# A change to a kernel

A Trainium2 kernel in raw Bass. Each change is traced through the code before it is run; then its result is given, and at the end why.

## The inputs

From the reference program:

~~~python
D_MODEL = 1024
BATCH = 1
SEQ = 512
DEPTH = 1
CHUNK = 64
D_MIX = D_MODEL
D_GMLP = D_MIX // 2
GMLP_GROUPS = 4
GMLP_GROUP_DIM = D_GMLP // GMLP_GROUPS
GMLP_BLOCK = 128
D_SB = D_MIX - D_GMLP
SB_HEADS = 8
SB_HEAD_DIM = D_SB // SB_HEADS
SB_QBLOCK = 128
N_EXPERTS = 64
TOP_K = 8
N_GROUPS = 8
TOPK_GROUPS = 4
D_EXPERT = D_MODEL // 4
D_SHARED = D_EXPERT
ROUTED_SCALE = 2.5
EPS = 1e-6
D_IN = 2 * D_GMLP + 3 * D_SB
kernel_name = 'hybrid_gmlp_stickbreak_moe_block'
_drawn_inputs = setup_inputs
def setup_inputs(seed: int = 0) -> dict:
    key = jax.random.key(seed)
    ks = jax.random.split(key, 24)
    n = lambda k, shape, s: jax.random.normal(k, shape, jnp.float32) * s
    L, D, E, F = DEPTH, D_MODEL, N_EXPERTS, D_EXPERT
    return {
        'x': n(ks[0], (BATCH, SEQ, D), 1.0),
        'c': n(ks[1], (BATCH, D), 1.0),
        'w_ada': n(ks[2], (L, D, 6 * D), 0.5 * D ** -0.5),
        'b_ada': n(ks[3], (L, 6 * D), 0.02),
        'g_pre_mix': 1.0 + n(ks[4], (L, D), 0.02),
        'w_in': n(ks[5], (L, D, D_IN), D ** -0.5),
        'ln_sgu_g': 1.0 + n(ks[6], (L, D_GMLP), 0.02),
        'ln_sgu_b': n(ks[7], (L, D_GMLP), 0.02),
        'w_spatial': n(ks[8], (L, GMLP_GROUPS, GMLP_BLOCK, GMLP_BLOCK), GMLP_BLOCK ** -0.5),
        'b_spatial': 1.0 + n(ks[9], (L, GMLP_GROUPS, GMLP_BLOCK), 0.1),
        'g_branch': 1.0 + n(ks[10], (L, D_MIX), 0.02),
        'w_out': n(ks[11], (L, D_MIX, D), D_MIX ** -0.5),
        'g_post_mix': 1.0 + n(ks[12], (L, D), 0.02),
        'g_pre_ffn': 1.0 + n(ks[13], (L, D), 0.02),
        'w_router': n(ks[14], (L, D, E), D ** -0.5),
        'router_bias': n(ks[15], (L, E), 0.01),
        'w_gate': n(ks[16], (L, E, D, F), D ** -0.5),
        'w_up': n(ks[17], (L, E, D, F), D ** -0.5),
        'w_down': n(ks[18], (L, E, F, D), F ** -0.5),
        'ws_gate': n(ks[19], (L, D, D_SHARED), D ** -0.5),
        'ws_up': n(ks[20], (L, D, D_SHARED), D ** -0.5),
        'ws_down': n(ks[21], (L, D_SHARED, D), D_SHARED ** -0.5),
        'g_post_ffn': 1.0 + n(ks[22], (L, D), 0.02),
    }
def setup_inputs(seed=0):
    import zlib
    import numpy as np
    out = dict(_drawn_inputs(seed))
    spreads = {}
    factors = {'g_pre_mix': 3.143,
     'ln_sgu_g': 6.824,
     'ln_sgu_b': 7.047,
     'g_branch': 4.027,
     'g_post_mix': 3.784,
     'g_post_ffn': 8.0}
    for name, (base, spread) in spreads.items():
        noise = np.random.default_rng([zlib.crc32(name.encode()), seed]).standard_normal(out[name].shape)
        drawn = base * np.exp(spread * noise) if base else spread * noise
        out[name] = __import__('jax').numpy.asarray(drawn.astype(out[name].dtype))
    for name, factor in factors.items():
        out[name] = (out[name] * factor).astype(out[name].dtype)
    return out
~~~

## The kernel

This version passes the check below. Parts that the changes do not touch are left out, as marked.

~~~python
from contextlib import ExitStack
import concourse.bass as bass
from concourse import mybir
F32 = mybir.dt.float32
F32R = mybir.dt.float32r
BF16 = mybir.dt.bfloat16
I32 = mybir.dt.int32
ALU = mybir.AluOpType
ACT = mybir.ActivationFunctionType
AX_X = mybir.AxisListType.X
P = 128
D = 1024
T = 512
TT = T // P
KD = D // P
# ... lines 16 to 23 left out
E = 64
# ... lines 25 to 28 left out
F = 256
KF = F // P
# ... lines 31 to 35 left out
LASTE = 8
MID = E - LASTE
COLS = E + OVER + LASTE + 6
VC = 6
NO_ROW = TOPK * T
SLOTS = 2
DC = 512
def block_kernel(nc, x, c, w_ada, b_ada, g_pre_mix, w_in, ln_sgu_g, ln_sgu_b, w_spatial, b_spatial,
                 g_branch, w_out, g_post_mix, g_pre_ffn, w_router, router_bias, w_gate, w_up,
                 w_down, ws_gate, ws_up, ws_down, g_post_ffn, out):
    with ExitStack() as ctx:
        def sem(name):
            return ctx.enter_context(nc.semaphore(name))
# ... lines 49 to 52 left out
        raw = at("raw", [P, SLOTS, 2, 2048], F32, 0)
        rawd = at("rawd", [P, SLOTS, KF, D], F32, 32 * KB)
        wdlo = at("wdlo", [P, SLOTS, KF, D], F32R, 32 * KB)
        wdhi = [at("wdhi0", [P, KF, DC], F32R, 116 * KB), at("wdhi1", [P, KF, DC], F32R, 189 * KB + 512)]
        acth = at("acth", [P, KF, P], F32R, 185 * KB)
        actl = at("actl", [P, KF, P], F32R, 188 * KB + 512)
        whi = at("whi", [P, SLOTS, 2, 2048], F32R, 48 * KB)
        wlo = [at("wlo0", [P, 2, 2048], F32R, 96 * KB), at("wlo1", [P, 2, 2048], F32R, 80 * KB)]
        yr = [at(f"yr{r}", [P, TT, D], F32, (0, 48, 96, 16, 64, 80, 32, 112)[r] * KB) for r in range(TOPK)]
        ada = [at(f"ada{s}", [P, 2, D], F32, (0, 8, 136, 112, 120, 128)[s] * KB) for s in range(ADA_SLOTS)]
        sh_row = at("sh_row", [1, D], F32, 188 * KB)
        acc = at("acc", [P, 2, D], F32, 16 * KB)
        grow = at("grow", [P, D], F32, 24 * KB)
# ... lines 66 to 77 left out
        wohi = at("wohi", [P, KD, D], F32R, 48 * KB)
        wolo = at("wolo", [P, KD, D], F32R, 0)
# ... lines 80 to 83 left out
        wsd = at("wsd", [P, KF, D], F32, 40 * KB)
        ga1 = at("ga1", [P, D], F32, 136 * KB)
        a2 = at("a2", [P, D], F32, 140 * KB)
# ... lines 87 to 89 left out
        xs = at("xs", [P, TT, D], F32, 144 * KB)
# ... lines 91 to 93 left out
        o_sb = at("o_sb", [P, 2, D], F32, 32 * KB)
# ... lines 95 to 98 left out
        ysb = [at("ysb0", [P, D], F32, 132 * KB), at("ysb1", [P, D], F32, 112 * KB)]
        b2 = at("b2", [P, D], F32, 176 * KB)
        ga2 = at("ga2", [P, D], F32, 180 * KB)
        junk = at("junk", [P, D], F32, 184 * KB)
# ... lines 103 to 114 left out
        def small(name, shape, dt):
            n = 1
            for s in shape[1:]:
                n *= s
            n *= 2 if dt == BF16 else 4
            t = at(name, shape, dt, smalls[0])
            smalls[0] += -(-n // 32) * 32
            return t
        posb = small("posb", [P, TT, COLS], F32)
        vtab = small("vtab", [P, TT, COLS, VC], BF16)
# ... lines 125 to 136 left out
        iotab = small("iotab", [P, P], BF16)
        s_onehot = at("s_onehot", [P, TT, P], BF16, 186 * KB)
        sg = small("sg", [P, F], F32)
        act_s = small("act_s", [P, KF, P], F32)
        actt = at("actt", [P, KF, P], F32, 184 * KB)
        sht = at("sht", [P, 2, KF, P], F32, 116 * KB)
        ysh = [at(f"ysh{t}", [P, D], F32, (140, 172, 136, 176)[t] * KB) for t in range(TT)]
# ... lines 144 to 168 left out
        extb = small("extb", [E, 1], BF16)
        iot32 = small("iot32", [E, OVER], F32)
        iote = small("iote", [E, 1], F32)
        tmp32 = small("tmp32", [E, OVER], F32)
        selx = small("selx", [E, OVER], F32)
        jm = small("jm", [E, OVER], F32)
        nover = small("nover", [1, 1], I32)
        npair = small("npair", [1, 1], I32)
        eid = small("eid", [1, E + OVER], I32)
        elast = small("elast", [1, LASTE], I32)
        offs = small("offs", [P, OVER], F32)
        idxg = [small(f"idxg{s}", [P, 1], I32) for s in range(SLOTS)]
        idxs = [small(f"idxs{s}", [P, 1], I32) for s in range(SLOTS)]
        vcur = small("vcur", [P, TT, VC], BF16)
        destr = at("destr", [P, COLS], I32, 187 * KB)
        slotv = at("slotv", [P, 2, COLS], F32, 187 * KB + 512)
        assert base + smalls[0] <= nc.sbuf_usable_end, (base + smalls[0], nc.sbuf_usable_end)
        ps = ctx.enter_context(nc.psum_tensor("ps", [P, 8 * BANK], F32))
        def bank(b, n=1):
            return ps[:, b * BANK:(b + n) * BANK]
        h_rows = nc.dram_tensor("h_rows", [T, D], F32, kind="Internal").ap()
        y_rows = nc.dram_tensor("y_rows", [TOPK * T, D], F32, kind="Internal").ap()
        c_in = sem("c_in")
        x_in = [sem(f"x_in{t}") for t in range(TT)]
        vec_in = sem("vec_in")
        col_in = sem("col_in")
        win_first = [sem(f"win_first{s}") for s in range(2)]
# ... lines 196 to 269 left out
        cnt_mm = sem("cnt_mm")
        count_mm = sem("count_mm")
        ext_ok = sem("ext_ok")
        start_mm = sem("start_mm")
        selx_ok = sem("selx_ok")
        over_mm = sem("over_mm")
        over_ok = sem("over_ok")
        fill_step = sem("fill_step")
        fill_ok = sem("fill_ok")
        gu_in = [[sem(f"gu_in{s}_{half}") for half in range(2)] for s in range(SLOTS)]
        wd_in = [sem(f"wd_in{s}") for s in range(SLOTS)]
# ... lines 281 to 286 stand in the diff
        scatter_go = sem("scatter_go")
        read_go = sem("read_go")
        gathered = [sem(f"gathered{s}") for s in range(SLOTS)]
        ht_tr = sem("ht_tr")
        hthi_ok = sem("hthi_ok")
        htlo_ok = sem("htlo_ok")
        gu_mm = sem("gu_mm")
        silu_ok = sem("silu_ok")
        act_ok = sem("act_ok")
        at_tr = sem("at_tr")
        actt_ok = sem("actt_ok")
        acth_ok = sem("acth_ok")
        actl_ok = sem("actl_ok")
        wdhi_ok = sem("wdhi_ok")
        wdlo_ok = sem("wdlo_ok")
# ... lines 302 to 304 left out
        scattered = [sem(f"scattered{s}") for s in range(SLOTS)]
# ... lines 306 to 319 left out
        wd_v = w_down.rearrange("e (p k) n -> e p (k n)", k=KF)
# ... lines 321 to 323 left out
        ADA_SLOT = [0, 1, 2, 3, 4, 5, 0, 1] + [n % 2 for n in range(FIRST, 24)]
# ... lines 325 to 331 left out
        VV_BANK = [5, 6, 7, 3]
# ... lines 333 to 345 left out
        def after(i, s, d):
            n = s + d
            return i + n // 2, n % 2
        def num(i, s):
            return i * 2 + s
# ... lines 351 to 354 left out
        def pair_out(ac, A, ct):
# ... lines 356 to 359 left out
            A(mixhi[1][:, ct, :], bank(6), ACT.Copy, scale=gb[:, 4 + ct:5 + ct]).then_inc(o_ev, 1)
        block = ctx.enter_context(nc.Block())
        @block.sync
        def _(sp):
# ... lines 364 to 370 left out
            for n in range(4 * len(CHUNKS)):
# ... lines 372 to 385 left out
                sp.dma_start(ada[ADA_SLOT[n]][:, :, :], ada_v[:, 2 * q:2 * q + 2, CHUNKS[g] * D:(CHUNKS[g] + 1) * D])\
# ... lines 387 to 394 left out
            def load_one(e, s, m_):
                sp.dma_start(raw[:, s, m_, :], (wg_v, wu_v)[m_][bass.ds(e, 1)].rearrange("e p f -> p (e f)"))\
# ... lines 397 to 400 left out
            def load_down(e, s):
                sp.dma_start(rawd[:, s].rearrange("p k n -> p (k n)"), wd_v[bass.ds(e, 1)].rearrange("e p f -> p (e f)"))\
                  .then_inc(wd_in[s], 16)
# ... lines 404 to 420 left out
            def refill(i, s, e):
                b = num(*after(i, s, -2))
# ... lines 423 to 425 left out
            with sp.Fori(2, MID // 2) as i:
                for s in range(SLOTS):
                    refill(i, s, num(i, s))
            sp.wait_ge(fill_ok, 1)
            m = sp.value_load(npair[0:1, 0:1], min_val=0, max_val=OVER // 2)
            with sp.Fori(MID // 2, m + E // 2) as i:
                for s in range(SLOTS):
                    e = sp.value_load(eid[0:1, bass.ds(num(i, s), 1)], min_val=0, max_val=E - 1)
                    refill(i, s, e)
            def rank_done(r):
                pairs = (MID + r) // 2
                sp.wait_ge(scattered[r % 2], m * 16 + 16 * (pairs + 1))
                sp.sem_inc(read_go, 1)
# ... lines 439 to 443 left out
            sp.sem_inc(read_go, 1)
            read_rank(0)
            sp.wait_ge(gu_mm, m * 2 + (E - 1))
            sp.sem_inc(read_go, 1)
# ... lines 448 to 450 left out
            sp.sem_inc(read_go, 1)
            read_rank(3)
            sp.wait_ge(gu_mm, m * 2 + E)
            sp.sem_inc(read_go, 1)
# ... lines 455 to 459 left out
            sp.sem_inc(read_go, 1)
# ... lines 461 to 465 left out
            for t in range(TT):
                for hf in range(2):
                    cols = slice(hf * 512, (hf + 1) * 512)
                    sp.wait_ge(out_ok, 2 * t + hf + 1)
                    sp.dma_start(out[t * P:(t + 1) * P, cols], xs[:, t, cols]).then_inc(out_done, 16)
            sp.wait_ge(out_done, 16 * 2 * TT)
        @block.gpsimd
        def _(gp):
# ... lines 474 to 488 left out
            gp.iota(iotab[:, :], [[1, P]], base=0, channel_multiplier=0, allow_small_or_imprecise_dtypes=True)
            gp.iota(iot32[:, :], [[1, OVER]], base=0, channel_multiplier=0, allow_small_or_imprecise_dtypes=True)
            gp.iota(eid[:, 0:E], [[1, E]], base=0, channel_multiplier=0)
            gp.iota(elast[:, :], [[1, LASTE]], base=MID, channel_multiplier=0)
# ... lines 493 to 497 left out
            gp.sem_inc(const_ok, 1)
# ... lines 499 to 501 left out
            for i in range(1, PIECES + 1):
# ... lines 503 to 509 left out
                if i >= 1:
                    j = i - 1
                    gp.wait_ge(wphi_ok, j + 1)
                    gp.tensor_tensor(wplo[:, j % 2, KH // 2:], wraw[:, j % 2, KH // 2:],
                                     wphi[:, j % 2, KH // 2:].bitcast(F32), ALU.subtract).then_inc(wplo_pool, 1)
# ... lines 515 to 520 left out
            for j in range(2 * KD):
                gp.wait_ge(wohi_ok, j + 1)
                cols = slice((j % 2) * 512, (j % 2 + 1) * 512)
                gp.tensor_tensor(wolo[:, j // 2, cols], woraw[:, j % WO_RING], wohi[:, j // 2, cols].bitcast(F32),
                                 ALU.subtract).then_inc(wolo_ok, 1)
# ... lines 526 to 532 left out
            gp.dma_start(wsd[:, :, :], ws_down.rearrange("(p k) n -> p k n", k=KF)).then_inc(wsd_in, 16)
            gp.memset(posb[:, :, E:COLS], -1.0)
            then(gp.memset(vtab[:, :, :, :], 0.0))
            for t in range(TT):
                then(gp.iota(vtab[:, t, :, 0], [[0, COLS]], base=(TT - 1 - t) * P * TOPK, channel_multiplier=0,
                             allow_small_or_imprecise_dtypes=True))
                then(gp.iota(vtab[:, t, :, 1], [[0, COLS]], base=P * TOPK, channel_multiplier=-TOPK,
                             allow_small_or_imprecise_dtypes=True))
            gp.sem_inc(const_ok, 1)
            def gather(i, s):
                gp.wait_ge(idx_ok, num(i, s) + 1)
                if not (isinstance(i, int) and i == 0):
                    gp.wait_ge(ht_tr, num(i, s) - 1)
                gp.sem_inc(gather_go, 1)
                gp.indirect_dma_start(out=hg[s][:, :, :].rearrange("p k q -> p (k q)"), out_offset=None,
                                      in_=h_rows, in_offset=bass.IndirectOffsetOnAxis(ap=idxg[s][:, 0:1], axis=0),
                                      bounds_check=last_row, oob_is_err=False).then_inc(gathered[s], 16)
            def scatter(i, s):
                gp.wait_ge(y_ok, num(i, s) + 1)
                gp.wait_ge(idxs_ok, num(i, s) + 1)
                gp.sem_inc(scatter_go, 1)
# ... lines 554 to 563 stand in the diff
            gp.wait_ge(h2_out[0], 16 * TT // 2)
            gp.wait_ge(h2_out[1], 16 * TT // 2)
# ... lines 566 to 572 stand in the diff
            with gp.If(n > 0):
                with gp.Fori(0, n) as j:
                    e = gp.value_load(eid[0:1, bass.ds(j + MID, 1)], min_val=0, max_val=E - 1)
                    gp.tensor_tensor(posb[:, :, bass.ds(j + E, 1)].rearrange("p t b -> p (t b)"),
                                     posb[:, :, bass.ds(e, 1)].rearrange("p t b -> p (t b)"),
                                     offs[:, bass.ds(j, 1)].to_broadcast([P, TT]), ALU.add).then_inc(fill_step, 1)
                    gp.tensor_copy(vtab[:, :, bass.ds(j + E, 1), :].rearrange("p t b v -> p t (b v)"),
                                   vtab[:, :, bass.ds(e, 1), :].rearrange("p t b v -> p t (b v)")).then_inc(fill_step, 1)
            m = gp.value_load(npair[0:1, 0:1], min_val=0, max_val=OVER // 2)
            gp.tensor_copy(posb[:, :, bass.ds(m * 2 + E, LASTE)], posb[:, :, MID:E]).then_inc(fill_step, 1)
            gp.tensor_copy(vtab[:, :, bass.ds(m * 2 + E, LASTE), :].rearrange("p t b v -> p t (b v)"),
                           vtab[:, :, MID:E, :].rearrange("p t b v -> p t (b v)")).then_inc(fill_step, 1)
            gp.tensor_copy(eid[:, bass.ds(m * 2 + MID, LASTE)], elast[:, :]).then_inc(fill_step, 1)
# ... lines 586 to 598 stand in the diff
        @block.scalar
        def _(ac):
            A = nc.scalar.activation
            step = [0]
            def then(ins):
                step[0] += 1
                ins.then_inc(a_step, 1)
                ac.wait_ge(a_step, step[0])
            def load(dst, src):
                ac.dma_start(dst, src).then_inc(vec_in, 16)
            def load_row(dst, src):
                ac.dma_start(dst, src).then_inc(row_in, 16)
            load(bsc[:, :], b_ada[SC1 * D:(SC1 + 1) * D].rearrange("(p k) -> p k", k=KD))
            load(bsh[:, :], b_ada[SH1 * D:(SH1 + 1) * D].rearrange("(p k) -> p k", k=KD))
# ... lines 613 to 627 left out
            for t in range(TT):
                A(z1[:, t].rearrange("p k q -> p q k"), xs[:, t, :].rearrange("p (q k) -> p q k", k=KD),
                  ACT.Copy, scale=rs[:, ST_X, t:t + 1]).then_inc(z_ok, 1)
            def piece_high(i):
# ... lines 632 to 637 left out
                A(wphi[:, i % 2], wraw[:, i % 2], ACT.Copy).then_inc(wphi_ok, 1)
            ac.wait_ge(sh_mm, 4)
            A(sh_row[:, :], bank(5, 2)[0:1, :], ACT.Copy).then_inc(sh_ok, 1)
# ... lines 641 to 650 left out
            def evacuate(g):
                for m in range(4):
                    ac.wait_ge(proj_mm, 8 * g + 4 + m + 1)
                    src = bank(VV_BANK[m] if g == 4 else m)
                    if g == 0:
                        ins = A(v_sb[:, m, :], src, ACT.Gelu_apprx_tanh, accum_out=stat[:, ST_VS, m:m + 1])
                    elif g == 1:
                        ins = A(u_sb[:, m, :], src, ACT.Gelu_apprx_tanh)
                    elif g == 2:
                        ins = A(qt[:, m, :], src, ACT.Copy, scale=HD ** -0.5)
                    elif g == 3:
                        ins = A(kt[:, m, :], src, ACT.Copy)
                    else:
                        ins = A(vv[:, m, :], src, ACT.Copy)
                    ins.then_inc(proj_ev, 1)
            def gated_out(k):
                ac.wait_ge(og_tr, k + 1)
                A(mixhi[0][:, k, :], bank(4), ACT.Copy, scale=gb[:, k:k + 1]).then_inc(og_ev, 1)
# ... lines 669 to 673 left out
            load_row(ga1[:, :], b_ada[GA1 * D:(GA1 + 1) * D].partition_broadcast(P))
            load_row(a2[:, :], b_ada[SC2 * D:(SC2 + 1) * D].partition_broadcast(P))
            load_row(b2[:, :], b_ada[SH2 * D:(SH2 + 1) * D].partition_broadcast(P))
            load_row(ga2[:, :], b_ada[GA2 * D:(GA2 + 1) * D].partition_broadcast(P))
# ... lines 678 to 711 left out
            for h in range(HEADS + 1):
                if 1 <= h < HEADS:
                    weights_act(h)
                if h >= 1:
# ... lines 716 to 719 left out
                    A(at_sb[:, g % 2, :], ps[:, 3 * BANK:3 * BANK + 1280], ACT.Copy).then_inc(a_ok, 1)
                if h <= HEADS:
                    for n in ((0, 1) if h == 0 else (2,) if h == 1 else range(2 * h - 1, min(2 * h + 1, 2 * KD))):
                        ac.wait_ge(wo_in[n % WO_RING], 16 * (n // WO_RING + 1))
                        A(wohi[:, n // 2, (n % 2) * 512:(n % 2 + 1) * 512], woraw[:, n % WO_RING], ACT.Copy)\
# ... lines 725 to 734 left out
            def shared_evac(t):
# ... lines 736 to 740 left out
                A(sht[:, t % 2], bank(6)[:, 0:F].rearrange("p (k q) -> p k q", k=KF), ACT.Copy)\
                    .then_inc(sat_ev, 1)
            def shared_rows(t):
                ac.wait_ge(sdn_mm, t + 1)
                A(ysh[t][:, :], bank(4, 2), ACT.Copy).then_inc(sdn_ev, 1)
            def high(i, s, m_):
                ac.wait_ge(gu_in[s][m_], i * 16 + 16)
                if m_ == 0:
                    if not (isinstance(i, int) and i == 0):
                        ac.wait_ge(gu_mm, num(i, s) - 1)
                A(whi[:, s, m_, :], raw[:, s, m_, :], ACT.Copy).then_inc(hi_ok, 1)
            def branch_g(t):
# ... lines 753 to 759 left out
                A(o_sb[:, t % 2, :], bank(b0, 2), ACT.Copy, scale=rs[:, ST_G, t:t + 1]).then_inc(wo_a, 1)
# ... lines 761 to 766 left out
            def rows_out(t):
                ac.wait_ge(h2_tr, t + 1)
                A(h2t[:, :, t * P:(t + 1) * P], bank(H2_BANK[t], 2).rearrange("p (k q) -> p k q", k=KD), ACT.Copy)\
                    .then_inc(h2_ev, 1)
            def silu(i, s):
                ac.wait_ge(gu_mm, num(i, s) + 1)
                A(sg[:, :], bank(GU_BANK[s])[:, 0:F], ACT.Silu).then_inc(silu_ok, 1)
            def ht_high(i, s):
                ac.wait_ge(ht_tr, num(i, s) + 1)
                A(hthi[s][:, :, :], bank(0, 2).rearrange("p (k q) -> p k q", k=KD), ACT.Copy).then_inc(hthi_ok, 1)
            def act_rows(i, s):
                ac.wait_ge(at_tr, num(i, s) + 1)
                A(actt[:, :, :], bank(3)[:, 0:F].rearrange("p (k q) -> p k q", k=KF), ACT.Copy).then_inc(actt_ok, 1)
                A(acth[:, :, :], bank(3)[:, 0:F].rearrange("p (k q) -> p k q", k=KF), ACT.Copy).then_inc(acth_ok, 1)
            def y_out(i, s):
                ac.wait_ge(dn_mm, num(i, s) + 1)
                if not (isinstance(i, int) and i == 0):
                    ac.wait_ge(scattered[s], i * 16)
                A(ysb[s][:, :], bank(4, 2), ACT.Copy).then_inc(y_ok, 1)
            def down_load(i, s, e):
                ac.dma_start(rawd[:, s].rearrange("p k n -> p (k n)"), wd_v[bass.ds(e, 1)].rearrange("e p f -> p (e f)"))\
# ... lines 788 to 794 stand in the diff
                    down_load(*after(i, s, -1), num(*after(i, s, -1)) if e is None else e)
                ht_high(i, s)
                if late >= 2:
                    down_high(*after(i, s, -2))
                high(i, s, 0)
                if late >= 2:
                    act_rows(*after(i, s, -2))
                high(i, s, 1)
                silu(*after(i, s, -1))
            for t in range(TT):
                branch_g(t)
# ... lines 806 to 841 left out
            with ac.Fori(3, MID // 2) as i:
                for s in range(SLOTS):
                    step_act(i, s, 3)
            ac.wait_ge(fill_ok, 1)
            m = ac.value_load(npair[0:1, 0:1], min_val=0, max_val=OVER // 2)
            with ac.Fori(MID // 2, m + E // 2) as i:
                for s in range(SLOTS):
                    e = ac.value_load(eid[0:1, bass.ds(num(*after(i, s, -1)), 1)], min_val=0, max_val=E - 1)
                    step_act(i, s, 3, e)
            last = m + (E // 2 - 1)
            e = ac.value_load(eid[0:1, bass.ds(m * 2 + (E - 1), 1)], min_val=0, max_val=E - 1)
            y_out(m + (E // 2 - 2), 1)
            down_load(last, 1, e)
# ... lines 855 to 862 stand in the diff
            ac.wait_ge(root_set, 1)
            for t in range(TT):
                ac.wait_ge(ypart_mm, t + 1)
                A(junk[:, :], bank(Y_BANK[t], 2), ACT.Square, accum_out=stat[:, ST_S, t:t + 1]).then_inc(sumsq, 1)
                take_root(ST_S, t, t + 1)
        @block.tensor
        def _(pe):
            mm = pe.matmul
            def transpose(o, i):
                return pe.transpose(o, i, ident[:, :])
            pe.wait_ge(const_ok, 1)
# ... lines 874 to 877 left out
            def shift_row(n):
                _, q = ada_piece(n)
                pe.wait_ge(ada_in[ADA_SLOT[n]], 16 * ada_count(n))
                for r in range(2):
                    k = 2 * q + r
                    for hf in range(2):
                        ins = mm(bank(5 + hf)[0:1, :], sc_col[:, k:k + 1], ada[ADA_SLOT[n]][:, r, hf * 512:(hf + 1) * 512],
# ... lines 885 to 896 left out
            for k in range(KD):
                ins = mm(ps[:, MODC + KD + k:MODC + KD + k + 1], shifts[:, k, :], ones[0:1, 0:1],
# ... lines 899 to 901 left out
            cols = acc[:, 0, :].rearrange("p (q k) -> p k q", k=KD)
            for k in range(KD):
                ins = mm(ps[:, MODC + k:MODC + k + 1], cols[:, k, :], ones[:, 0:1], start=True, stop=True)
            ins.then_inc(mod_mm, 1)
            def modulation_row(ch):
# ... lines 907 to 909 left out
                for hf in range(2):
                    ins = mm(bank(6 + hf), ones[:, :], acc[:, ch % 2, hf * 512:(hf + 1) * 512],
                             start=True, stop=True)
                ins.then_inc(mod_mm, 1)
            def project_first():
                pe.wait_ge(wplo_dve, 1)
                pe.wait_ge(wplo_pool, 1)
                for k in range(KH):
# ... lines 918 to 921 left out
                    for m in range(4):
                        toks = slice(m * P, (m + 1) * P)
                        mm(bank(m), h1hi[:, k, toks], wh, start=(k == 0), stop=False)
                        mm(bank(m), h1hi[:, k, toks], wl, start=False, stop=False)
                        ins = mm(bank(m), h1lo[:, k, toks], wh, start=False, stop=False)
                        if k == KH - 1:
                            ins.then_inc(proj_mm, 1)
            def project(i, between=None):
# ... lines 930 to 934 left out
                for m in range(4):
# ... lines 936 to 943 left out
                    for k in range(KH):
                        wh, wl = wphi[:, i % 2, k, :], wplo[:, i % 2, k, :]
                        hh, hl = h1hi[:, KH * h + k, :], h1lo[:, KH * h + k, :]
                        for n, (w, x_) in enumerate(((wh, hh), (wl, hh), (wh, hl))):
# ... lines 948 to 951 left out
                            ins = mm(bank(VV_BANK[m] if g == 4 else m), st, mv, start=(h == 0 and k == 0 and n == 0),
                                     stop=(h == 1 and k == KH - 1 and n == 2))
                    ins.then_inc(proj_mm, 1)
            def mix(g):
                if g >= 2:
                    pe.wait_ge(og_ok, g - 1)
                mm(bank(4 + g % 2), wspt[:, g, :], v_sb[:, :, g * P:(g + 1) * P], start=True, stop=True)\
# ... lines 959 to 989 left out
            def scores_mm(h):
# ... lines 991 to 995 left out
                for t in (3, 2, 0, 1):
                    mm(ps[:, ZOFF[t]:ZOFF[t] + ZW[t]], qt[r0:r0 + HD, ct, t * P:(t + 1) * P],
                       kt[r0:r0 + HD, ct, 0:ZW[t]], start=(t != 0), stop=True, skip_group_check=True)
                for t in (3, 2, 0, 1):
                    o = ZOFF[t] + P * t
                    ins = mm(ps[:, o:o + P], identb[:, :], negmask[:, :], start=False, stop=True,
# ... lines 1002 to 1019 left out
            def values_mm(h):
# ... lines 1021 to 1024 left out
                for j in range(TT):
                    ins = mm(bank(6)[r0:r0 + HD, j * P:T], vv[:, j, h * HD:(h + 1) * HD],
# ... lines 1027 to 1029 left out
            def squares_mm(ct):
                pe.wait_ge(o_ev, ct + 1)
                for t in range(TT):
                    ins = mm(ps[:, 7 * BANK + 4 * t + ct:7 * BANK + 4 * t + ct + 1], sq[:, t * P:(t + 1) * P],
                             ones[:, 0:1], start=True, stop=True)
                ins.then_inc(ss_mm, 1)
            def out_half(t, br):
                b0 = (t % 2) * 4 + 2 * br
                for hf in range(2):
                    for k in range(4):
                        for n, (m_, w) in enumerate(((mixhi, wohi), (mixhi, wolo), (mixlo, wohi))):
                            ins = mm(bank(b0 + hf), m_[br][:, k, t * P:(t + 1) * P],
                                     w[:, 4 * br + k, hf * 512:(hf + 1) * 512],
# ... lines 1043 to 1082 left out
            def router(t):
                pe.wait_ge(h2_ev, t + 1)
                for k in range(KD):
                    ins = mm(ps[:, 2 * BANK + t * E:2 * BANK + (t + 1) * E], h2t[:, k, t * P:(t + 1) * P],
# ... lines 1087 to 1089 left out
            def shared_up(t):
                for k in range(KD):
                    ins = mm(bank(SH_BANK[t]), h2t[:, k, t * P:(t + 1) * P], wsgu[:, :, k, :],
                             start=(k == 0), stop=(k == KD - 1))
                ins.then_inc(sgu_mm, 1)
            def shared_tr(t):
# ... lines 1096 to 1100 left out
                for k in range(KF):
                    ins = transpose(bank(6)[:, k * P:(k + 1) * P], act_s[:, k, :])
                ins.then_inc(sat_tr, 1)
            def shared_down(t):
# ... lines 1105 to 1107 left out
                for hf in range(2):
                    for k in range(KF):
                        ins = mm(bank(4 + hf), sht[:, t % 2, k, :], wsd[:, k, hf * 512:(hf + 1) * 512],
                                 start=(k == 0), stop=(k == KF - 1))
                ins.then_inc(sdn_mm, 1)
            def positions():
                pe.wait_ge(sel_ok, 1)
                for t in range(TT):
                    for t2 in range(t + 1):
                        ins = mm(ps[:, 7 * BANK + t * E:7 * BANK + (t + 1) * E], (ustrb if t2 == t else onesb)[:, :],
                                 selb[:, t2, :], start=(t2 == 0), stop=(t2 == t))
                ins.then_inc(cnt_mm, 1)
            def tokens():
                for t in range(TT):
                    ins = mm(ps[0:E, OV:OV + 1], selb[:, t, :], onesb[:, 0:1], start=(t == 0), stop=(t == TT - 1))
                ins.then_inc(count_mm, 1)
            def indices(i, s):
                pe.wait_ge(onehot_ok, num(i, s) + 1)
                for t in range(TT):
                    ins = mm(ps[:, 7 * BANK:7 * BANK + VC], s_onehot[:, t, :], vcur[:, t, :],
                             start=(t == 0), stop=(t == TT - 1))
                ins.then_inc(idx_mm, 1)
            def rows_in(i, s):
                pe.wait_ge(gathered[s], i * 16 + 16)
                if not (isinstance(i, int) and num(i, s) == 0):
                    pe.wait_ge(htlo_ok, num(i, s))
# ... lines 1134 to 1136 left out
            def gate_up(i, s, k0, k1):
                if k0 == 0:
                    pe.wait_ge(htlo_ok, num(i, s) + 1)
                    pe.wait_ge(lo_dve, num(i, s) * 2 + 2)
                for k in range(k0, k1):
                    hi, lo = whi[:, s, :, k * F:(k + 1) * F], wlo[s][:, :, k * F:(k + 1) * F]
                    out_ = bank(GU_BANK[s])
                    mm(out_, hthi[s][:, k, :], hi, start=(k == 0), stop=False)
                    mm(out_, hthi[s][:, k, :], lo, start=False, stop=False)
                    ins = mm(out_, htlo[s][:, k, :], hi, start=False, stop=(k == KD - 1))
                if k1 == KD:
                    ins.then_inc(gu_mm, 1)
            def acts_tr(i, s):
                pe.wait_ge(act_ok, num(i, s) + 1)
                for k in range(KF):
# ... lines 1152 to 1169 stand in the diff
                indices(*after(i, s, 3))
                gate_up(i, s, 0, 3)
                acts_tr(*after(i, s, -1))
                gate_up(i, s, 3, KD)
                down(*after(i, s, -1))
            out_proj(0)
            out_proj(1)
            out_proj(2)
            h2_transposes(0)
            out_proj(3)
            h2_transposes(1)
# ... lines 1181 to 1209 left out
            mm(ps[0:E, OV + 1:OV + 2], ustrb[0:E, 0:E], extb[:, :], start=True, stop=True)
            mm(ps[0:1, OV + 2:OV + 3], extb[:, :], onesb[0:E, 0:1], start=True, stop=True).then_inc(start_mm, 1)
# ... lines 1212 to 1215 left out
            mm(ps[0:1, OV + 64:OV + 64 + OVER], iote[:, :], selx[:, :], start=True, stop=True)
            mm(ps[:, OV + 128:OV + 128 + OVER], ones[0:E, :], jm[:, :], start=True, stop=True).then_inc(over_mm, 1)
            pe.wait_ge(over_ok, 1)
            block_pe(0, 1)
            with pe.Fori(1, E // 2) as i:
                for s in range(SLOTS):
                    block_pe(i, s)
            m = pe.value_load(npair[0:1, 0:1], min_val=0, max_val=OVER // 2)
            with pe.If(m > 0):
                with pe.Fori(E // 2, m + E // 2) as i:
                    for s in range(SLOTS):
# ... lines 1227 to 1229 left out
            def add_rows(t, rows, first=False, last=False):
                for hf in range(2):
                    ins = mm(bank(Y_BANK[t] + hf), ident[:, :], rows[:, hf * 512:(hf + 1) * 512], start=first, stop=last)
# ... lines 1233 to 1238 left out
            for t in range(TT):
# ... lines 1240 to 1243 left out
                add_rows(t, yr[7][:, t, :], last=True).then_inc(ypart_mm, 1)
        @block.vector
        def _(v):
# ... lines 1247 to 1254 left out
            def factor(st, width, c0=0, c1=TT, src=None, wait=True, between=None):
# ... lines 1256 to 1259 left out
                V.tensor_scalar(vv_, stat[:, st, c0:c1] if src is None else src, 1.0 / width, EPS,
# ... lines 1261 to 1271 left out
            def weigh_piece(n):
# ... lines 1273 to 1277 left out
                for r in range(2):
                    k = 2 * q + r
                    src = ada[ADA_SLOT[n]][:, r, :]
                    if k == 0:
                        ins = V.tensor_scalar(acc[:, a, :], src, sc_col[:, 0:1], None, ALU.mult)
                    else:
                        ins = V.scalar_tensor_tensor(out=acc[:, a, :], in0=src, scalar=sc_col[:, k:k + 1],
# ... lines 1285 to 1290 left out
                if q == 3:
                    v.sem_inc(acc_ok, 1)
            def low_out(br, k, src):
                return V.scalar_tensor_tensor(out=mixlo[br][:, k, :], in0=src,
                                              scalar=gb[:, 4 * br + k:4 * br + k + 1],
                                              in1=mixhi[br][:, k, :].bitcast(F32), op0=ALU.mult, op1=ALU.subtract)
# ... lines 1297 to 1299 left out
            factor(ST_X, D)
            v.sem_inc(rs_x_ok, 1)
            def piece_low(i):
                v.wait_ge(wphi_ok, i + 1)
                V.tensor_tensor(wplo[:, i % 2, 0:KH // 2], wraw[:, i % 2, 0:KH // 2],
                                wphi[:, i % 2, 0:KH // 2].bitcast(F32), ALU.subtract).then_inc(wplo_dve, 1)
# ... lines 1306 to 1317 left out
            for k in range(KD):
                v.wait_ge(h1_act, k + 1)
                then(V.tensor_copy(h1hi[:, k, :], h1f[:, k % 2]))
                V.tensor_tensor(h1lo[:, k, :], h1f[:, k % 2], h1hi[:, k, :].bitcast(F32), ALU.subtract)\
# ... lines 1322 to 1342 left out
            for i in range(2, PIECES):
# ... lines 1344 to 1362 left out
                if i == 9:
# ... lines 1364 to 1368 left out
                    v.sem_inc(rs_g_ok, 1)
# ... lines 1370 to 1408 left out
            v.sem_inc(rs_sb_ok, 1)
# ... lines 1410 to 1414 left out
            def residual(t):
                o = o_sb[:, t % 2, :]
                factor(ST_S, D, t, t + 1)
# ... lines 1418 to 1420 left out
            def second_norm(t):
                o = o_sb[:, t % 2, :]
                factor(ST_O, D, t, t + 1)
# ... lines 1424 to 1437 left out
            def shared_act(t):
# ... lines 1439 to 1441 left out
                V.tensor_tensor(act_s[:, :, :].rearrange("p k q -> p q k"),
                                bank(SH_BANK[t])[:, F:2 * F].rearrange("p (q k) -> p q k", k=KF),
                                sg[:, :].rearrange("p (q k) -> p q k", k=KF), ALU.mult).then_inc(sact_ok, 1)
# ... lines 1445 to 1447 left out
            then(V.tensor_tensor(biased[:, :, :], scores[:, :, :],
                                 rb[:, :].unsqueeze(1).to_broadcast([P, TT, E]), ALU.add))
# ... lines 1450 to 1454 left out
            mine = gs[:, :, :].unsqueeze(3).to_broadcast([P, TT, EG, EG])
            other = gs[:, :, :].unsqueeze(2).to_broadcast([P, TT, EG, EG])
# ... lines 1457 to 1461 left out
            then(V.tensor_tensor(gcmp2[:, :, :, :], other, mine, ALU.is_equal))
# ... lines 1463 to 1468 left out
            gmb = gm[:, :, :].unsqueeze(3).to_broadcast([P, TT, EG, EPG])
# ... lines 1470 to 1493 left out
            then(V.tensor_tensor(rank[:, :, :], rank[:, :, :], sel[:, :, :], ALU.subtract))
            v.wait_ge(const_ok, 2)
            V.tensor_scalar(vtab[:, :, 0:E, 2], rank[:, :, :], -1.0, None, ALU.mult)
            for part_ in range(3):
                then(V.tensor_copy(vtab[:, :, 0:E, 3 + part_], gates[:, :, :]))
                if part_ < 2:
                    then(V.tensor_tensor(gates[:, :, :], gates[:, :, :], vtab[:, :, 0:E, 3 + part_], ALU.subtract))
# ... lines 1501 to 1504 left out
            then(V.tensor_scalar(posb[:, :, 0:E], posm[:, :, :], -1.0, None, ALU.add))
# ... lines 1506 to 1513 left out
            def over_select():
# ... lines 1515 to 1519 left out
                then(V.tensor_scalar(tmp32[:, :], iot32[:, :], ext[:, 1:2], None, ALU.subtract))
                then(V.tensor_scalar(selx[:, :], tmp32[:, :], 0.0, None, ALU.is_ge))
                then(V.scalar_tensor_tensor(out=selx[:, :], in0=tmp32[:, :], scalar=ext[:, 0:1], in1=selx[:, :],
                                            op0=ALU.is_lt, op1=ALU.mult))
                then(V.scalar_tensor_tensor(out=jm[:, :], in0=tmp32[:, :], scalar=1.0, in1=selx[:, :],
                                            op0=ALU.add, op1=ALU.mult))
                V.tensor_scalar(jm[:, :], jm[:, :], -float(P), None, ALU.mult).then_inc(selx_ok, 1)
            def over_tables():
                v.wait_ge(over_mm, 1)
                V.tensor_copy(offs[:, :], ps[:, OV + 128:OV + 128 + OVER])
                V.tensor_copy(eid[:, MID:MID + OVER], ps[0:1, OV + 64:OV + 64 + OVER]).then_inc(over_ok, 1)
            def col(tile, b):
# ... lines 1532 to 1539 stand in the diff
                for t in range(TT):
                    pcol = posb[:, t, b:b + 1] if isinstance(b, int) else posb[:, t, bass.ds(b, 1)]
                    ins = V.tensor_scalar(s_onehot[:, t, :], iotab[:, :], pcol, None, ALU.is_equal)
                ins.then_inc(onehot_ok, 1)
            def tables(i, s):
                b = num(i, s)
                v.wait_ge(idx_mm, b + 1)
                if not (isinstance(i, int) and i == 0):
                    v.wait_ge(gathered[s], i * 16)
                both = slotv[:, :, b] if isinstance(b, int) else slotv[:, :, bass.ds(b, 1)].rearrange("p a b -> p (a b)")
                V.tensor_reduce(both, ps[:, 7 * BANK:7 * BANK + VC].rearrange("p (a c) -> p a c", a=2),
# ... lines 1551 to 1557 left out
            def low(i, s, m_):
                v.wait_ge(hi_ok, num(i, s) * 2 + (m_ + 1))
                V.tensor_tensor(wlo[s][:, m_, :], raw[:, s, m_, :], whi[:, s, m_, :].bitcast(F32),
                                ALU.subtract).then_inc(lo_dve, 1)
            def times_up(i, s):
                v.wait_ge(silu_ok, num(i, s) + 1)
                gate_ = slotv[:, 1, num(i, s):num(i, s) + 1] if isinstance(i, int) else slotv[:, 1, bass.ds(num(i, s), 1)]
                V.scalar_tensor_tensor(out=act_s[:, :, :].rearrange("p k q -> p q k"),
                                       in0=sg[:, :].rearrange("p (q k) -> p q k", k=KF), scalar=gate_,
                                       in1=bank(GU_BANK[s])[:, F:2 * F].rearrange("p (q k) -> p q k", k=KF),
                                       op0=ALU.mult, op1=ALU.mult).then_inc(act_ok, 1)
            def ht_low(i, s):
                v.wait_ge(hthi_ok, num(i, s) + 1)
                V.tensor_tensor(htlo[s][:, :, :], bank(0, 2).rearrange("p (k q) -> p k q", k=KD),
                                hthi[s][:, :, :].bitcast(F32), ALU.subtract).then_inc(htlo_ok, 1)
            def rows_of(i, s):
                if not (isinstance(i, int) and i == 0):
# ... lines 1575 to 1595 stand in the diff
                low(i, s, 1)
                times_up(*after(i, s, -1))
            onehot(0, 0)
            tables(0, 0)
            onehot(0, 1)
            tables(0, 1)
            onehot(1, 0)
            low(0, 0, 0)
            low(0, 0, 1)
            shared_act(3)
            tables(1, 0)
            onehot(1, 1)
            over_count()
            v.wait_ge(sat_tr, TT)
            ht_low(0, 0)
            low(0, 1, 0)
            over_select()
            tables(1, 1)
            onehot(2, 0)
            low(0, 1, 1)
            ht_low(0, 1)
            over_tables()
            times_up(0, 0)
            step_dve(1, 0, late=2)
# ... lines 1620 to 1634 stand in the diff
            act_low(last, 0)
            def shared_rank0(t):
                y = yr[0][:, t, :]
                then(V.tensor_tensor(y, y, ysh[t][:, :], ALU.add))
            v.wait_ge(y_in[0], 16)
            shared_rank0(0)
            shared_rank0(1)
            times_up(last, 1)
            down_low(last, 1)
            rows_of(last, 0)
            shared_rank0(2)
            act_low(last, 1)
            rows_of(last, 1)
# ... lines 1648 to 1660 left out
            def rows_done(t):
                factor(ST_S, D, t, t + 1, between=lambda: weighted(t))
                for hf in range(2):
                    cols = slice(hf * 512, (hf + 1) * 512)
                    V.scalar_tensor_tensor(out=xs[:, t, cols], in0=yr[0][:, t, cols], scalar=rs[:, ST_S, t:t + 1],
                                           in1=xs[:, t, cols], op0=ALU.mult, op1=ALU.add).then_inc(out_ok, 1)
# ... lines 1667 to 1671 left out
def kernel(**inputs):
# ... lines 1673 to 1684 left out
    args.append(nc.dram_tensor("out_0_dram", (T, D), _mybir.dt.float32, kind="ExternalOutput").ap())
    block_kernel(nc, *args)
    r = _run(nc, [arrays], core_ids=[0])
    return r.results[0]["out_0_dram"].reshape(1, T, D)
~~~

## The check

Each version is built for the chip and then run in the instruction-level simulator with its race detector on. The run must end, and the outputs must be finite and agree with the reference within bounds. A version can fail by a data race, a semaphore race, a deadlock, NaN or inf, wrong values, a read of memory that it has not written, or a refusal by the build. The simulator fills memory that was never written with NaN and refuses most reads of bytes that still belong to an earlier tile.

## Change 1, to the kernel above

~~~diff
--- before.py
+++ after.py
@@ -281,6 +281,7 @@
         hi_ok = sem("hi_ok")
         lo_dve = sem("lo_dve")
         onehot_ok = sem("onehot_ok")
+        onehot_go = sem("onehot_go")
         idx_mm = sem("idx_mm")
         idx_ok = sem("idx_ok")
         gather_go = sem("gather_go")
@@ -554,10 +555,22 @@
                 gp.indirect_dma_start(out=y_rows, out_offset=bass.IndirectOffsetOnAxis(ap=idxs[s][:, 0:1], axis=0),
                                       in_=ysb[s][:, :], in_offset=None,
                                       bounds_check=last_routed, oob_is_err=False).then_inc(scattered[s], 16)
-            def step_pool(i, s, late=True):
+            def onehot(i, s, shift):
+                b = num(i, s) + shift
+                gp.wait_ge(idx_mm, num(i, s))
+                gp.sem_inc(onehot_go, 1)
+                src = vtab[:, :, b, :] if isinstance(b, int) else \
+                    vtab[:, :, bass.ds(b, 1), :].rearrange("p t b v -> p t (b v)")
+                gp.tensor_copy(vcur[:, :, :], src)
+                pcol = posb[:, :, b:b + 1] if isinstance(b, int) else posb[:, :, bass.ds(b, 1)]
+                gp.tensor_tensor(s_onehot[:, :, :], iotab[:, :].unsqueeze(1).to_broadcast([P, TT, P]),
+                                 pcol.to_broadcast([P, TT, P]), ALU.is_equal).then_inc(onehot_ok, 1)
+            def step_pool(i, s, late=True, ahead=True, shift=0):
                 if late:
                     scatter(*after(i, s, -3))
                 gather(*after(i, s, 2))
+                if ahead:
+                    onehot(*after(i, s, 3), shift)
             gp.wait_ge(wo_mm, TT)
             gp.memset(hg[0][:, :, :], 0.0)
             then(gp.memset(hg[1][:, :, :], 0.0))
@@ -566,7 +579,7 @@
             gather(0, 0)
             gather(0, 1)
             gather(1, 0)
-            step_pool(0, 1, late=False)
+            step_pool(0, 1, late=False, ahead=False)
             step_pool(1, 0, late=False)
             gp.wait_ge(over_ok, 1)
             n = gp.value_load(nover[0:1, 0:1], min_val=0, max_val=OVER)
@@ -586,13 +599,14 @@
             gp.wait_ge(fill_step, n * 2 + 3)
             gp.sem_inc(fill_ok, 1)
             step_pool(1, 1)
-            with gp.Fori(2, E // 2) as i:
+            with gp.Fori(2, MID // 2 - 2) as i:
                 for s in range(SLOTS):
                     step_pool(i, s)
-            with gp.If(m > 0):
-                with gp.Fori(E // 2, m + E // 2) as i:
-                    for s in range(SLOTS):
-                        step_pool(i, s)
+            for b in range(MID - 4, MID):
+                step_pool(b // 2, b % 2, shift=LASTE if b + 3 >= MID else 0)
+            with gp.Fori(MID // 2, m + E // 2) as i:
+                for s in range(SLOTS):
+                    step_pool(i, s, shift=LASTE)
             scatter(m + (E // 2 - 2), 1)
             scatter(m + (E // 2 - 1), 0)
             scatter(m + (E // 2 - 1), 1)
@@ -788,7 +802,8 @@
                   .then_inc(wd_in[s], 16)
             def down_high(i, s):
                 ac.wait_ge(wd_in[s], i * 16 + 16)
-                A(wdhi[s][:, :, :], rawd[:, s, :, 0:DC], ACT.Copy).then_inc(wdhi_ok, 1)
+                for hf in range(2):
+                    A(wdhi[hf][:, :, :], rawd[:, s, :, hf * DC:(hf + 1) * DC], ACT.Copy).then_inc(wdhi_ok, 1)
             def step_act(i, s, late, e=None):
                 if late >= 3:
                     y_out(*after(i, s, -3))
@@ -855,8 +870,8 @@
             down_high(last, 0)
             act_rows(last, 0)
             silu(last, 1)
+            y_out(last, 0)
             down_high(last, 1)
-            y_out(last, 0)
             act_rows(last, 1)
             y_out(last, 1)
             A(root[:, ST_O, 0:1], ones[:, 0:1], ACT.Sqrt).then_inc(root_set, 1)
@@ -1152,18 +1167,16 @@
                     ins = transpose(ps[:, 3 * BANK + k * P:3 * BANK + (k + 1) * P], act_s[:, k, :])
                 ins.then_inc(at_tr, 1)
             def down(i, s):
-                pe.wait_ge(wd_in[s], i * 16 + 16)
-                pe.wait_ge(actt_ok, num(i, s) + 1)
+                pe.wait_ge(actl_ok, num(i, s) + 1)
                 if not (isinstance(i, int) and num(i, s) == 0):
                     pe.wait_ge(y_ok, num(i, s))
-                for k in range(KF):
-                    mm(bank(5), actt[:, k, :], rawd[:, s, k, DC:D], start=(k == 0), stop=(k == KF - 1))
-                pe.wait_ge(wdlo_ok, num(i, s) + 1)
-                pe.wait_ge(actl_ok, num(i, s) + 1)
-                for k in range(KF):
-                    for j, (a_, w) in enumerate(((acth, wdhi[s][:, k, :]), (acth, wdlo[:, s, k, 0:DC]),
-                                                 (actl, wdhi[s][:, k, :]))):
-                        ins = mm(bank(4), a_[:, k, :], w, start=(k == 0 and j == 0), stop=(k == KF - 1 and j == 2))
+                for hf in range(2):
+                    pe.wait_ge(wdlo_ok, num(i, s) * 2 + (hf + 1))
+                    for k in range(KF):
+                        hi, lo = wdhi[hf][:, k, :], wdlo[:, s, k, hf * DC:(hf + 1) * DC]
+                        mm(bank(4 + hf), acth[:, k, :], hi, start=(k == 0), stop=False)
+                        mm(bank(4 + hf), acth[:, k, :], lo, start=False, stop=False)
+                        ins = mm(bank(4 + hf), actl[:, k, :], hi, start=False, stop=(k == KF - 1))
                 ins.then_inc(dn_mm, 1)
             def block_pe(i, s):
                 rows_in(*after(i, s, 1))
@@ -1532,8 +1545,8 @@
                 if isinstance(b, int):
                     return tile[:, b:b + 1]
                 return tile[:, bass.ds(b, 1)]
-            def onehot(i, s, shift=0):
-                b = num(i, s) + shift
+            def onehot(i, s):
+                b = num(i, s)
                 src = vtab[:, :, b, :] if isinstance(b, int) else \
                     vtab[:, :, bass.ds(b, 1), :].rearrange("p t b v -> p t (b v)")
                 V.tensor_copy(vcur[:, :, :], src)
@@ -1575,21 +1588,22 @@
                     v.wait_ge(scattered[s], i * 16)
                 V.tensor_copy(idxs[s][:, :], col(destr, num(i, s))).then_inc(idxs_ok, 1)
             def down_low(i, s):
-                v.wait_ge(wdhi_ok, num(i, s) + 1)
-                V.tensor_tensor(wdlo[:, s, :, 0:DC], rawd[:, s, :, 0:DC], wdhi[s][:, :, :].bitcast(F32), ALU.subtract)\
-                 .then_inc(wdlo_ok, 1)
+                for hf in range(2):
+                    cols = slice(hf * DC, (hf + 1) * DC)
+                    v.wait_ge(wdhi_ok, num(i, s) * 2 + (hf + 1))
+                    V.tensor_tensor(wdlo[:, s, :, cols], rawd[:, s, :, cols], wdhi[hf][:, :, :].bitcast(F32),
+                                    ALU.subtract).then_inc(wdlo_ok, 1)
             def act_low(i, s):
                 v.wait_ge(acth_ok, num(i, s) + 1)
                 V.tensor_tensor(actl[:, :, :], actt[:, :, :], acth[:, :, :].bitcast(F32), ALU.subtract)\
                  .then_inc(actl_ok, 1)
-            def step_dve(i, s, late=3, shift=0):
+            def step_dve(i, s, late=3):
                 if late >= 3:
                     rows_of(*after(i, s, -3))
                 tables(*after(i, s, 2))
                 ht_low(i, s)
                 if late >= 2:
                     down_low(*after(i, s, -2))
-                onehot(*after(i, s, 3), shift)
                 if late >= 2:
                     act_low(*after(i, s, -2))
                 low(i, s, 0)
@@ -1620,15 +1634,14 @@
             for b in range(3, 6):
                 step_dve(b // 2, b % 2)
             v.wait_ge(fill_ok, 1)
-            with v.Fori(3, MID // 2 - 2) as i:
+            with v.Fori(3, E // 2) as i:
                 for s in range(SLOTS):
                     step_dve(i, s)
-            for b in range(MID - 4, MID):
-                step_dve(b // 2, b % 2, shift=LASTE if b + 3 >= MID else 0)
             m = v.value_load(npair[0:1, 0:1], min_val=0, max_val=OVER // 2)
-            with v.Fori(MID // 2, m + E // 2) as i:
-                for s in range(SLOTS):
-                    step_dve(i, s, shift=LASTE)
+            with v.If(m > 0):
+                with v.Fori(E // 2, m + E // 2) as i:
+                    for s in range(SLOTS):
+                        step_dve(i, s)
             last = m + (E // 2 - 1)
             rows_of(m + (E // 2 - 2), 1)
             down_low(last, 0)
~~~

### Trace

1. The hunks, in order.
- Semaphores: adds `onehot_go`.
- Pool: a new `onehot(i, s, shift)` writing `vcur` and `s_onehot` from `vtab`, `posb`, `iotab`, incrementing `onehot_ok`; `step_pool` gains `ahead` and `shift`; the prologue and loops are re-split around MID.
- Scalar: `down_high` writes `wdhi[0]` and `wdhi[1]` for each block, and `wdhi_ok` counts two per block; the tail puts `y_out(last, 0)` before `down_high(last, 1)`.
- Tensor: `down` splits both halves, banks 4 and 5; its waits on `wd_in` and `actt_ok` go.
- Vector: `onehot` loses `shift` and leaves `step_dve`; `down_low` covers both halves, `wdlo_ok` counts two; loops merged and an `If(m > 0)` added.

2. Block coverage. Write n = 2i+s, MID = 56, E = 64. Vector calls `onehot` for blocks 0 to 4. Pool: `step_pool(0, 1, ..., ahead=False)` makes none; `step_pool(1, 0)` is n=2 and makes block 5; `step_pool(1, 1)` makes 6; `Fori(2, 26)` is n=4..51, blocks 7..54; the unrolled b=52..55 makes 55..58; `Fori(28, m+32)` is n=56..2m+63, blocks 59..2m+66. No gap, no repeat. PE's last `indices` is block 2m+66 in step 2m+63, so counts agree. Shift: b=52 gives block 55, shift 0; b=53 gives block 56, column 64. The highest column is 2m+74, at most OVER+74, inside COLS = OVER+78. Vector steps run n=6..63 and then 64..2m+63, as many as before.

3. Is `onehot_ok` now a semaphore with two unordered incrementers? Vector gives increments 1 to 5. Pool's first waits `gp.wait_ge(idx_mm, num(i, s))` with num=5, so `indices(4)` is complete, and PE ran that only after `onehot_ok` reached 5. All Vector increments precede Pool's first. `idx_mm` has one incrementer. `onehot_go` is waited on by no printed line. The total semaphore count is not fully printed.

4. Single buffers `vcur` and `s_onehot`. Pool writes block n+3 after `idx_mm` ≥ n+3, so PE has finished `indices(n+2)`. PE reads after `onehot_ok` ≥ n+4. The increment sits on the second Pool instruction, `tensor_tensor`, while `tensor_copy` to `vcur` carries none. Each core does its own share in turn, and the second completes only when all eight cores are done, so the earlier copy is covered too.

5. PSUM bank 7: PE's `indices(n+3)` overwrites what Vector's `tables(n+2)` reduces. Formerly Vector's order (`tables` before `onehot`) protected this. What protects it now? `step_pool` runs `gather(*after(i, s, 2))` first, whose `gp.wait_ge(idx_ok, num(i, s) + 1)` waits for `tables(n+2)`; only then is `onehot(n+3)` issued. For the first, `gather(2,0)` waits `idx_ok` ≥ 5, then block 5. The increment of `idx_ok` is in left-out lines, but the index derives from that reduce, so the bank read comes before it. The bank stays ordered.

6. Does Pool read written data? Block 5's columns of `posb` and `vtab` are read before Pool's `over_ok` wait. Vector wrote those of `posb` and components 2 to 5 of `vtab` before its own `onehot(0, 0)`, and `idx_mm` ≥ 5 chains through `onehot_ok`; components 0 and 1 of `vtab` are Pool's own iotas, each waited for. Columns 64 and up are read only after `gp.wait_ge(fill_step, n * 2 + 3)`. `iotab` is Pool's own early iota, over the same partitions. Nothing unwritten is read.

7. Legality of the new Pool operands: all SBUF, so the Trainium skill's ban on GpSimd touching PSUM is respected. `iotab[:, :].unsqueeze(1)` gives [128,1,128] broadcast to [128,4,128]; `pcol` [128,4,1] is broadcast likewise; out is [128,4,128] bf16. Mixed dtypes are computed in fp32; 0..127 is exact in bf16. `vcur` takes [128,4,6] in both the static and the `bass.ds` form. Whether the build takes `is_equal` on this engine the Trainium skill does not say; a residual risk.

8. `wdhi` reused by every block. `down_high(n-2)` in `step_act` n follows `y_out(n-3)`, which waits `dn_mm` ≥ n-2: PE is done with block n-3, and PE had waited for both `wdlo_ok` increments, so Vector's read is done too. First trips: step 2 (late=2) does block 0; step 3 does `y_out(0,0)` and then block 1. Tail: `y_out(m + (E // 2 - 2), 1)` precedes `down_high(last, 0)`, and the moved `y_out(last, 0)` precedes `down_high(last, 1)`. Without that move the tail would race; with it, it is ordered.

9. Counts: block b raises `wdhi_ok` to 2b+2; Vector waits 2b+1, 2b+2; PE waits the same of `wdlo_ok`. `wdlo` and `rawd` share 32 KB. Scalar reads half hf before its increment, Vector then rewrites only that half in place, and PE no longer reads `rawd`. The removed `wd_in` wait is implied by `down_high`'s wait. The removed `actt_ok` wait is replaced by `actl_ok`, which follows `acth_ok`. Overwrites of `actt`, `acth`, `actl` follow `dn_mm` of the block before.

10. `down` operands: F32R [128,128] by F32R [128,512], one bank per half, each half with its own start and stop. `y_ok` ≥ n protects both banks, as `y_out` reads `bank(4, 2)`. `dn_mm` on the last matmul covers both, since matmuls complete in order.

11. Addresses. `wdhi0` is 116 to 120 KB, `wdhi1` 189.5 to 193.5 KB. `yr[7]` spans 112 to 128 KB and `wdhi0` is now used by (last, 1). `rank_done(7)` waits `scattered[1]` for 32+m blocks, so block (last, 1) is scattered and its `down` finished. `yr[6]` at 32 KB already had to wait for the last `down`, which read `rawd` slot 1; its guard is left out. `wdhi1` is first written one step earlier; `actl` ends at 189.5 KB, and any early tenant there is left out.

12. Cycle test. PE block n needs Pool step n: `scatter(n-3)`, needing `y_out(n-3)` from PE block n-2, and `gather(n+2)`, needing `tables(n+2)` from `indices(n+2)` in block n-1. `down(n-1)` needs Scalar step n+1, whose `ht_high(n+1)` needs `rows_in(n+1)`, earlier in the same PE block. Fill: `over_tables` precedes `step_dve(1, 0)`; Pool's step 2 needs only PE block 1; the fill then runs before step 3. Tail: `y_out(last, 0)` needs `down(last, 0)`, which needs `act_low(last, 0)`, ahead of Vector's later waits. No cycle.

13. Nothing printed breaks. The riskiest new access is PE's overwrite of bank 7 with Vector out of the one-hot chain, closed by the `idx_ok` wait in `gather`; next is the shared `wdhi`, closed by `y_out`'s `dn_mm` wait. Residual doubts are Pool's `is_equal` and the left-out address tenants. A pass is expected.

Verdict before the run: it passes the check (chance of passing: 80 in 100).

### Result

The version was refused by the build.

~~~text
AssertionError: tensor_tensor on nc.gpsimd: is_equal with in0 dt.bfloat16, in1 dt.float32 and out dt.bfloat16 has no Pool-engine datapath: with a floating-point out the Pool engine runs only pow, or add, subtract and mult on floating-point inputs (neuron-cc: NCC_IBIR766 "the Pool engine only supports pow/add/subtract/mult for float TensorTensor", or NCC_IXCG966 / NCC_IXCG083 when in0 is a 32- or 64-bit integer); use nc.vector.tensor_tensor
  line 473, in block_kernel: @block.gpsimd
  line 583, in _: step_pool(1, 0, late=False)
  line 573, in step_pool: onehot(*after(i, s, 3), shift)
  line 566, in onehot: gp.tensor_tensor(s_onehot[:, :, :], iotab[:, :].unsqueeze(1).to_broadcast([P, TT, P]),
~~~

## Trying a fix

Step 7 of the trace only left this open as a doubt. The refused instruction is the new Pool `gp.tensor_tensor(s_onehot..., ALU.is_equal)`, reached through `step_pool(1, 0, late=False)`. Its in0 `iotab` is bfloat16, in1 `pcol` from `posb` is float32, and out `s_onehot` is bfloat16. With a floating-point out, the Pool engine's two-tensor form takes only pow, add, subtract and mult. The change set this off by turning Vector's four `V.tensor_scalar` compares into one Pool `tensor_tensor`. A repair that keeps the move has to build the same 0/1 table on Pool without a two-tensor compare, and raise `onehot_ok` once per block. The per-partition scalar form, once for each `t`, keeps the move to Pool. The other printed Pool `tensor_tensor` calls are subtract and add.

~~~diff
--- before.py
+++ after.py
@@ -563,7 +563,8 @@
                     vtab[:, :, bass.ds(b, 1), :].rearrange("p t b v -> p t (b v)")
                 gp.tensor_copy(vcur[:, :, :], src)
-                pcol = posb[:, :, b:b + 1] if isinstance(b, int) else posb[:, :, bass.ds(b, 1)]
-                gp.tensor_tensor(s_onehot[:, :, :], iotab[:, :].unsqueeze(1).to_broadcast([P, TT, P]),
-                                 pcol.to_broadcast([P, TT, P]), ALU.is_equal).then_inc(onehot_ok, 1)
+                for t in range(TT):
+                    pcol = posb[:, t, b:b + 1] if isinstance(b, int) else posb[:, t, bass.ds(b, 1)]
+                    ins = gp.tensor_scalar(s_onehot[:, t, :], iotab[:, :], pcol, None, ALU.is_equal)
+                ins.then_inc(onehot_ok, 1)
             def step_pool(i, s, late=True, ahead=True, shift=0):
                 if late:
~~~

The two-tensor compare is gone. Each of the four instructions compares `iotab` with one [P, 1] column of `posb`, as Vector's printed `onehot` does. Only the last raises `onehot_ok`; every Pool core reaches it after its share of the earlier writes, so the count and coverage hold, and no space is added. The main risk is that the build also refuses `is_equal` in Pool's scalar form; left-out tenants under `wdhi1` are a smaller one. Chance of passing: 72 in 100.

The patched version passed the check.

The run confirms that the build takes `is_equal` in Pool's scalar form, with a `posb` column picked by `bass.ds` as the scalar, and that the whole version then passes; it was not run on a chip. The patch cures the fault for the check and adds no wait. It gives up only the single compare per block, for four. No other printed place needs the same mend. The tenants near `wdhi1`, whose lines are partly left out, raised no fault in this run.

## Why change 1 failed

The deciding rule comes from the build's message: an operation is accepted per instruction form and output type, so placing a comparison on Pool is a question about the form, not only about the engine. It is a rule on the engine, the instruction form, the ALU operation and the dtypes, and not an ordering fault. Before the change these lines were safe because the comparison ran on Vector as `V.tensor_scalar(..., ALU.is_equal)`.

On a chip. The build refuses this version, so no program exists and nothing reaches a chip.

The trace in hindsight. Step 7 went wrong. It reached the deciding instruction and called whether the build takes `is_equal` on this engine "a residual risk", then step 13 forecast a pass. It checked memory space, shapes, broadcast and exactness, but left the ALU operation open and gave that doubt too little weight. The printed code held a clue: every printed `tensor_tensor` on Pool is `ALU.subtract` or `ALU.add`, while comparisons such as `ALU.is_equal` and `ALU.is_ge` stand on Vector. That is suggestive, not proof; the rule itself had to be known.

Step 11 is wrong that any early tenant near `wdhi1` is left out: `sh_row` is printed at 188 KB and, with 4 KB, runs to 192 KB, over the start of `wdhi1` at 189.5 KB. Its write by Scalar is printed as well, but not all of its uses are, so that this overlap is harmless rests on left-out lines and on the passing run. The recounts hold: Pool's `onehot` covers blocks 5 to 2m+66, the highest column is 2m+74, and `wdhi_ok` and `wdlo_ok` reach 2b+2. The patched version keeps these ordering and count lines.

To carry over. When a comparison moves from Vector to Pool, check the ALU operation against what Pool accepts for that very instruction and output dtype: a floating-point-output `tensor_tensor` there takes only pow, or add, subtract and mult on floating-point inputs, whereas the `tensor_scalar` form of `is_equal` was accepted here.
